# A change to a kernel

A Trainium2 kernel in raw Bass. Each change is traced through the code before it is run; then its result is given, and at the end why.

## The inputs

From the reference program:

~~~python
D_MODEL = 1024
BATCH = 1
SEQ = 512
DEPTH = 1
MIX_WIDTH = D_MODEL
CONV_WIDTH = MIX_WIDTH // 2
CONV_GROUPS = 8
CONV_K = 3
RET_WIDTH = MIX_WIDTH - CONV_WIDTH
RET_HEADS = 4
RET_HEAD_DIM = RET_WIDTH // RET_HEADS
RET_CHUNK = 128
ROPE_BASE = 10000.0
D_FF = 4 * D_MODEL
NORM_EPS = 1e-6
IN_COLS = 3 * CONV_WIDTH + 4 * RET_WIDTH
HEAD_DIM = 64
N_FOX_HEADS = 8
N_DSA_HEADS = 8
N_IDX_HEADS = 4
IDX_DIM = 64
TOPK_MAX = 256
Q_BLOCK = 128
N_BUCKETS = 32
MAX_DISTANCE = 128
D_FF_2 = 4 * D_MODEL
EPS = 1e-6
FOX_W = N_FOX_HEADS * HEAD_DIM
DSA_W = N_DSA_HEADS * HEAD_DIM
SPLIT_SIZES = [
    FOX_W, FOX_W, FOX_W,
    N_FOX_HEADS,
    DSA_W, DSA_W, DSA_W,
    N_IDX_HEADS * IDX_DIM,
    IDX_DIM,
    N_IDX_HEADS,
    D_MODEL, D_MODEL,
]
D_IN = int(sum(SPLIT_SIZES))
SPLIT_POINTS = [int(v) for v in np.cumsum(SPLIT_SIZES)[:-1]]
_drawn_inputs = setup_inputs
def setup_inputs(seed=0):
    out = dict(first_inputs(seed))
    for name, value in second_inputs(seed + 1).items():
        if name != "x":
            out[name + "_2"] = value
    return out
def setup_inputs(seed=0):
    import zlib
    import numpy as np
    out = dict(_drawn_inputs(seed))
    spreads = {}
    factors = {'ret_norm_g': 2.887,
     'g_norm1_2': 5.156,
     'b_forget_2': 7.234,
     'g_norm2_2': 3.928,
     'g_final_2': 2.906}
    for name, (base, spread) in spreads.items():
        noise = np.random.default_rng([zlib.crc32(name.encode()), seed]).standard_normal(out[name].shape)
        drawn = base * np.exp(spread * noise) if base else spread * noise
        out[name] = __import__('jax').numpy.asarray(drawn.astype(out[name].dtype))
    for name, factor in factors.items():
        out[name] = (out[name] * factor).astype(out[name].dtype)
    return out
~~~

## The kernel

This version passes the check below. Parts that the changes do not touch are left out, as marked.

~~~python
from contextlib import ExitStack
import concourse.bass as bass
import numpy as np
from concourse import mybir
F32 = mybir.dt.float32
F32R = mybir.dt.float32r
BF16 = mybir.dt.bfloat16
ALU = mybir.AluOpType
ACT = mybir.ActivationFunctionType
P = 128
T = 512
NT = T // P
D = 1024
KC = D // P
QW = D // 2
NQ = QW // P
DFF = 4 * D
NF = DFF // D
HEADS = 8
HD = 64
IDX_HEADS = 4
TOPK = min(256, T // 4)
EPS = 1e-6
SLOTS = 4
AHEAD = 2
BUCKETS = 32
NREL = T + P
MASKED = -3.0e38
TAKEN = -3.4e38
SA, SB, TR, OU = 4, 5, 6, 7
TURNS = (TR, 3)
W1_CB, W1_CC, W1_CH, W1_RQ, W1_RK, W1_RV, W1_RG = [n * QW for n in range(7)]
SPLITS = [QW] * 3 + [HEADS] + [QW] * 3 + [IDX_HEADS * HD, HD, IDX_HEADS, D, D]
(W2_FQ, W2_FK, W2_FV, W2_F, W2_DQ, W2_DK, W2_DV, W2_QI, W2_KI, W2_WI, W2_GF, W2_GD) = [
    sum(SPLITS[:n]) for n in range(12)]
# ... lines 36 to 38 left out
VAT = {}
_n = 0
for _name, _rows in VECS:
    VAT[_name] = _n
    _n += _rows
NVEC = _n
# ... lines 45 to 51 left out
TAT = {}
# ... lines 53 to 68 left out
    half = P // 2
# ... lines 70 to 78 left out
def selection_plan(shares):
    rounds = [(i, n) for i in range(1, NT) for n in range(TOPK // 8)]
    total = sum(i + 1.5 for i, _ in rounds)
    plan, done, part, upto = [[] for _ in shares], 0.0, 0, shares[0]
    for i, n in rounds:
        while part < len(shares) - 1 and done / total * sum(shares) >= upto:
            part += 1
            upto += shares[part]
        plan[part].append((i, n))
        done += i + 1.5
    return plan
# ... lines 90 to 93 left out
def wait(eng, sem, n):
    if not isinstance(n, int) or n > 0:
        eng.wait_ge(sem, n)
class Stage:
    def __init__(self, before, n, k, dmas=()):
        self.base = [b + (before.n if before and s < before.k else 0)
                     for s, b in enumerate(before.base if before else [1] * SLOTS)]
        self.raws = [b + (16 * before.n * before.dmas[s] if before and s < before.k else 0)
                     for s, b in enumerate(before.raws if before else [0] * SLOTS)]
        self.n, self.k = n, k
        self.dmas = list(dmas) or [1] * SLOTS
    def turn(self, s, i):
        return self.base[s] + i
    def landed(self, s, i):
        return self.raws[s] + 16 * self.dmas[s] * (i + 1)
def build(nc, tab, x, norm1_g, w_in, conv_w, conv_norm_g, ret_norm_g, w_out, norm2_g, w_up, w_down,
          final_norm_g, c_2, w_ada_2, b_ada_2, g_norm1_2, w_in_2, b_forget_2, rel_bias_2,
          w_branch_fox_2, w_branch_dsa_2, w_out_2, g_norm2_2, w_mlp1_2, w_mlp2_2, g_final_2, out):
    ds = bass.ds
    rows = {"norm1_g": norm1_g, "conv_w": conv_w, "conv_norm_g": conv_norm_g, "ret_norm_g": ret_norm_g,
            "norm2_g": norm2_g, "final_norm_g": final_norm_g, "c_2": c_2, "g_norm1_2": g_norm1_2,
            "g_norm2_2": g_norm2_2, "g_final_2": g_final_2, "b_ada_2": b_ada_2}
    st_ret = Stage(None, NQ, 4)
    st_conv = Stage(st_ret, NQ, 3)
# ... lines 118 to 124 stand in the diff
    bias_rows = nc.dram_tensor("bias_rows", [HEADS, P, NREL], F32).ap()
    forget_rows = nc.dram_tensor("forget_rows", [HEADS, T], F32).ap()
    ctx = ExitStack()
    with ctx:
        def sb(name, shape, dt=F32, where=ctx):
            return where.enter_context(nc.sbuf_tensor(name, shape, dt))
        sems = {}
        def sem(name):
            if name not in sems:
                sems[name] = ctx.enter_context(nc.semaphore(name))
# ... lines 135 to 141 stand in the diff
        ident = small[:, TAT["ident"]:TAT["ident"] + P]
        group64 = small[:, TAT["group64"]:TAT["group64"] + P]
# ... lines 144 to 146 left out
        vec = sb("vec", [P, NVEC])
        ada = sb("ada", [P, 6 * KC])
        gain1, gain2 = sb("gain1", [P, KC]), sb("gain2", [P, KC])
        gsq = sb("gsq", [P, KC])
# ... lines 151 to 154 left out
        top8 = sb("top8", [P, 8])
# ... lines 156 to 158 left out
        one = ExitStack()
# ... lines 160 to 174 left out
        prod, ycv = sb("prod", [P, T + 2], where=mix), sb("ycv", [P, T], where=mix)
        r1 = sb("r1", [P, T], where=mix)
        ccs, r1sq = vf, qf
        mix.close()
        adaw = sb("adaw", [P, 2, 6 * D // 4], where=one)
        gones = sb("gones", [P, P], where=one)
        one.close()
        pre = ExitStack()
        vrow = sb("vrow", [NVEC, P], where=pre)
        oneh = sb("oneh", [BUCKETS, NREL], where=pre)
        rbias = sb("rbias", [BUCKETS, HEADS], where=pre)
# ... lines 186 to 197 stand in the diff
        fw = sb("fw", [P, T], where=index)
        index.close()
        prob = sb("prob", [P, 2, T], where=two)
        probt = sb("probt", [P, NT, T], where=two)
        two.close()
        last = ExitStack()
        otok = sb("otok", [P, NT, D], where=last)
        last.close()
        ps = ctx.enter_context(nc.psum_tensor("ps", [P, 8, T], F32))
        raw_ready = [sem(f"raw_ready{s}") for s in range(SLOTS)]
        hi_ready = [sem(f"hi_ready{s}") for s in range(SLOTS)]
        lo_ready = [sem(f"lo_ready{s}") for s in range(SLOTS)]
        used = [sem(f"used{s}") for s in range(SLOTS)]
        bank_free = [sem(f"bank_free{s}") for s in range(SLOTS)]
        block = ctx.enter_context(nc.Block())
        @block.sync
        def _(sp):
            def load(st, s, i, *pairs):
                if st.raws[s] == 0:
                    sp.wait_ge(sem("x_in0"), 16)
                else:
                    sp.wait_ge(raw_ready[s], st.raws[s])
                wait(sp, lo_ready[s], st.turn(s, i))
                dst = raw[:, s, :].rearrange("p (k m) -> p k m", k=KC)
                for cut, src in pairs:
                    sp.dma_start(cut(dst), src).then_inc(raw_ready[s], 16)
            def whole(dst):
                return dst
            def cols(w, at, n=P):
                return w.rearrange("(k p) n -> p k n", p=P)[:, :, ds(at, n)]
# ... lines 228 to 263 left out
            def mlp(st, up, down, with_ada):
                with sp.Fori(0, NF) as q:
                    for d in range(2):
                        with sp.Fori(0, 2) as i:
                            for s in range(4):
                                if d == 0:
                                    src = cols(up, q * D + i * 4 * P + s * P)
                                else:
                                    src = down.rearrange("(q k p) n -> q p k n", q=NF, p=P)[
# ... lines 273 to 275 left out
                                if with_ada and s % 2:
                                    b = s // 2
                                    sp.wait_ge(sem(f"ada_used{b}"), q * 4 + 2 * d + i + 1)
                                    sp.wait_ge(sem("mix_done"), 1)
                                    src = w_ada_2.rearrange("(q k p) n -> q k p n", q=NF, p=P)[
# ... lines 281 to 283 left out
            mlp(st_mlp, w_up, w_down, True)
            load(st_idx, 0, 0, (whole, cols(w_in_2, W2_QI)))
            load(st_idx, 1, 0, (whole, cols(w_in_2, W2_QI + P)))
            load(st_idx, 2, 0, (lambda d: d[:, :, 0:HD], cols(w_in_2, W2_KI, HD)),
                 (lambda d: d[:, :, HD:HD + HEADS], cols(w_in_2, W2_F, HEADS)),
# ... lines 289 to 310 stand in the diff
                     (lambda d: d[:, NQ:KC, :], cols(w_branch_dsa_2, m * P)))
            with sp.Fori(0, KC // 4) as i:
                for s in range(4):
                    load(st_out2, s, i, (whole, cols(w_out_2, i * 4 * P + s * P)))
            mlp(st_mlp2, w_mlp1_2, w_mlp2_2, False)
            for i in range(NT):
                sp.wait_ge(sem("otok0"), i + 1)
                sp.wait_ge(sem("otok1"), i + 1)
                sp.dma_start(out[0, i * P:(i + 1) * P, :], otok[:, i, :]).then_inc(sem("out"), 16)
            sp.wait_ge(sem("out"), 16 * NT)
        @block.gpsimd
        def _(pool):
            for s in range(SLOTS):
                pool.sem_inc(lo_ready[s], 1)
            pool.memset(ones[:], 1.0).then_inc(sem("const"), 1)
            pool.memset(epsc[:], EPS).then_inc(sem("const"), 1)
            def lo(st, s, i):
# ... lines 328 to 334 stand in the diff
                else:
                    with pool.Fori(0, st.n) as i:
                        for s in range(st.k):
                            lo(st, s, i)
        @block.tensor
        def _(pe):
            def unit(st, s, i, r_hi, r_lo, chunk_ready=None, part=(0, KC), cols=P, ks=range(KC), bank=None,
                     opens=True, closes=True):
                bank = s if bank is None else bank
                if opens:
                    pe.wait_ge(lo_ready[s], st.turn(s, i) + 1)
                    wait(pe, bank_free[s], st.turn(s, i))
                last = None
                for k in ks[part[0]:part[1]]:
                    if chunk_ready:
                        chunk_ready(k)
                    c = slice(k * P, k * P + cols)
                    for w, r in ((w_hi, r_hi), (w_hi, r_lo), (w_lo, r_hi)):
                        last = pe.matmul(ps[0:cols, bank, :], w[:, s, c], r[:, k, :],
                                         start=(k == ks[0] and w is w_hi and r is r_hi),
                                         stop=(k == ks[-1] and w is w_lo))
                if closes:
                    last.then_inc(used[s], 1)
# ... lines 358 to 399 left out
            def turn_v(src, dst_sem):
                for i in range(NT):
                    last = pe.transpose(ps[:, TR, i * P:(i + 1) * P], src[:, i * P:(i + 1) * P], ident)
                last.then_inc(sem(dst_sem), 1)
# ... lines 404 to 500 left out
            def ada_columns(m0, m1, done):
                for m in range(m0, m1):
                    last = pe.matmul(ps[:, SB, m:m + 1], acc[:, m * P:(m + 1) * P], ones[:, 0:1], start=True, stop=True)
# ... lines 504 to 519 left out
            def turn_wi():
                pe.wait_ge(sem("fw_ready"), 1)
                for i in range(NT):
                    last = pe.transpose(ps[:, TR, i * 64:i * 64 + 32 + IDX_HEADS],
                                        fw[0:32 + IDX_HEADS, i * P:(i + 1) * P],
                                        ident[0:32 + IDX_HEADS, 0:32 + IDX_HEADS])
                last.then_inc(sem("wi_turned"), 1)
            def idx_scores(n):
# ... lines 528 to 531 left out
                if n >= 2:
                    pe.wait_ge(sem("relu_ready"), n - 1)
                b = HD * (h % 2)
                pe.matmul(ps[:, SA + n % 2, 0:(i + 1) * P], qi[b:b + HD, h // 2, i * P:(i + 1) * P],
# ... lines 536 to 550 stand in the diff
                else:
# ... lines 552 to 582 stand in the diff
                    t_step(p, 2 * a + 1)
# ... lines 584 to 622 stand in the diff
                for b, k0 in ((2, 0), (SA, NQ)):
                    for k in range(k0, k0 + NQ):
                        pe.wait_ge(sem("att_y"), k + 1)
                        c = slice(k * P, (k + 1) * P)
                        for w, r in ((w_hi, y_hi), (w_hi, y_lo), (w_lo, y_hi)):
                            last = pe.matmul(ps[:, b, :], w[:, 2, c], r[:, k, :],
# ... lines 629 to 635 stand in the diff
                unit(st_bra, 1, m, u_hi, u_lo)
                branch(m)
            two_units(st_out2, 0, m_hi, m_lo, lambda k: pe.wait_ge(sem("m_ready"), k + 1))
            for s in range(2, 4):
                unit(st_out2, s, 0, m_hi, m_lo)
# ... lines 641 to 651 left out
            for s in range(4):
                unit(st_mlp2, s, NF * 4 - 1, y_hi, y_lo)
                pe.wait_ge(sem("x_gained"), s + 1)
                for i in range(NT):
                    last = turn_out(s, i)
# ... lines 657 to 666 left out
            for i in range(NT):
                last = pe.matmul(ps[:, 3, i:i + 1], nsq[:, (KC - 1) % 2, i * P:(i + 1) * P], ones[:, 0:1],
# ... lines 669 to 678 left out
        def _(act):
            def ahead(st, s, i):
                t = s + AHEAD
                if t >= st.k:
                    t, i = t - st.k, i + 1
                act.wait_ge(raw_ready[t], st.landed(t, i))
                wait(act, used[t], st.turn(t, i))
                act.activation(w_hi[:, t, :], raw[:, t, :], ACT.Copy).then_inc(hi_ready[t], 1)
# ... lines 687 to 872 left out
            act.activation(ki[HD:P, :], ps[0:HD, 2, :], ACT.Copy).then_inc(sem("ki_ready"), 1)
            act.wait_ge(sem("fw_ready"), 1)
            act.wait_ge(sem("ki_ready"), 2)
            act.sem_inc(bank_free[2], 1)
            for s in range(3):
                act.wait_ge(bank_free[s], st_idx.turn(s, 0) + 1)
                act.sem_inc(sem("qi_ready"), 1)
            act.wait_ge(sem("fgate_abs"), 1)
            act.activation(nt[0:HEADS, 1, :], nt[0:HEADS, 1, :], ACT.Exp, scale=-1.0).then_inc(sem("fgate_exp"), 1)
# ... lines 882 to 884 left out
            def relu(n):
                i = n // IDX_HEADS + 1
                if n == 0:
                    act.wait_ge(sem("x_final"), KC)
                act.wait_ge(sem("idx_s"), n + 1)
                if n >= 2:
# ... lines 891 to 954 stand in the diff
                act.activation(nsq[:, s, :], ps[:, s, :], ACT.Sigmoid).then_inc(sem("gate_ready"), 1)
                act.wait_ge(sem("gate_ready"), 2 * m + s + 1)
                act.sem_inc(bank_free[s], 1)
            def m_round(m):
# ... lines 959 to 970 stand in the diff
            ahead(st_bra, 2, 0)
            m_round(0)
            with act.Fori(1, KC) as m:
                ahead(st_bra, 0, m)
                gate(0, m)
                ahead(st_bra, 1, m)
# ... lines 977 to 995 left out
        def _(dve):
# ... lines 997 to 1012 left out
            def norm(name, gain, shift):
# ... lines 1014 to 1033 left out
                for m in range(KC):
# ... lines 1035 to 1039 left out
                    else:
                        dve.wait_ge(sem("norm_shift"), m + 1)
                        dve.scalar_tensor_tensor(nt[:, m % 3, :], xres[:, m, :], gain(m), nsq[:, m % 2, :],
                                                 ALU.mult, ALU.add).then_inc(sem("norm_t"), 1)
# ... lines 1044 to 1046 left out
            def col(name):
                return lambda m: vec[:, VAT[name] + m:VAT[name] + m + 1]
            for s in range(SLOTS):
                dve.sem_inc(bank_free[s], 1)
            for b in range(2):
                dve.sem_inc(sem(f"ada_used{b}"), 1)
            dve.sem_inc(sem("acc_done"), 1)
# ... lines 1054 to 1060 stand in the diff
            def gained_lo(name, m, at):
                dve.wait_ge(sem("norm_hi"), before(name) + m + 1)
                dve.scalar_tensor_tensor(u_lo[:, m, :], xres[:, m, :], col(at)(m), u_hi[:, m, :],
                                         ALU.mult, ALU.subtract).then_inc(sem("norm_u"), 1)
# ... lines 1065 to 1074 left out
            dve.reciprocal(r1[:], r1[:]).then_inc(sem("norm_rinv"), 1)
# ... lines 1076 to 1153 left out
            def conv(j):
# ... lines 1155 to 1164 left out
                dve.wait_ge(used[2], st_conv.turn(2, j) + 1)
                dve.tensor_tensor(ycv[:], ps[:, 2, :], ycv[:], ALU.mult).then_inc(bank_free[2], 1)
                dve.wait_ge(bank_free[2], st_conv.turn(2, j) + 1)
                dve.tensor_tensor(ycv[:], ycv[:], r1[:], ALU.mult).then_inc(sem("ycv_done"), 1)
            def conv_norm(p):
# ... lines 1170 to 1172 left out
                dve.scalar_tensor_tensor(nt[:, 0, :], ycv[:], vec[:, ds(VAT["conv_norm_g"] + p, 1)], sg[:],
                                         ALU.mult, ALU.mult).then_inc(sem("conv_t"), 1)
                dve.wait_ge(sem("conv_hi"), p + 1)
                dve.tensor_tensor(y_lo[:, ds(p, 1), :], nt[:, 0:1, :], y_hi[:, ds(p, 1), :], ALU.subtract
# ... lines 1177 to 1188 stand in the diff
                conv_norm(j - 1)
                conv(j)
            conv_norm(NQ - 1)
            dve.wait_ge(sem("ycv_ready"), NQ)
            dve.sem_inc(sem("mix_done"), 1)
            def add(st, n, s, i, m, scale, done):
                dve.wait_ge(used[s], st.turn(s, n) + 1)
                dve.wait_ge(bank_free[s], st.turn(s, n))
                dve.scalar_tensor_tensor(xres[:, ds(m, 1), :], ps[:, s:s + 1, :], scale, xres[:, ds(m, 1), :],
                                         ALU.mult, ALU.add).then_inc(sem(done), 1)
                dve.wait_ge(sem(done), i + 1)
                dve.sem_inc(bank_free[s], 1)
# ... lines 1201 to 1234 left out
                    dve.tensor_tensor(gain1[:], gain1[:], vec[:, VAT["final_norm_g"]:VAT["final_norm_g"] + KC],
                                      ALU.mult).then_inc(sem("gains"), 1)
            def mlp(st, name, scale, with_ada, next_norm, factor=None):
# ... lines 1238 to 1290 left out
                with dve.Fori(first, NF - 1) as q:
                    up(q)
                    with dve.Fori(0, 2) as i:
                        down(q, i)
                up(NF - 1)
                clear_total(next_norm)
                for i in range(2):
# ... lines 1298 to 1305 stand in the diff
            norm("n3", lambda m: gain1[:, m:m + 1], shift=0)
            modulation(1)
# ... lines 1308 to 1315 left out
            dve.wait_ge(sem("masks"), 2)
            dve.tensor_copy(sel[:, 0, 0:P], causalb[:]).then_inc(sem("sel_ready"), 1)
# ... lines 1318 to 1320 left out
            dve.tensor_scalar(nt[0:HEADS, 1, :], f, bfor[:, 0:1], None, ALU.add).then_inc(sem("fgate_z"), 1)
            dve.tensor_scalar(nt[0:HEADS, 2, :], f, bfor[:, 0:1], 0.0, ALU.add, ALU.min).then_inc(sem("fgate_z"), 1)
            dve.wait_ge(sem("fgate_z"), 2)
            dve.scalar_tensor_tensor(nt[0:HEADS, 1, :], nt[0:HEADS, 2, :], -2.0, nt[0:HEADS, 1, :],
                                     ALU.mult, ALU.add).then_inc(sem("fgate_abs"), 1)
            dve.memset(nrs[0:HEADS, :], 1.0).then_inc(sem("fgate_abs"), 1)
            dve.wait_ge(sem("wi_turned"), 1)
            for i in range(NT):
                last = dve.tensor_scalar(wtok[:, IDX_HEADS * i:IDX_HEADS * (i + 1)],
                                         ps[:, TR, i * 64 + 32:i * 64 + 32 + IDX_HEADS], IDX_HEADS ** -0.5, None, ALU.mult)
            last.then_inc(sem("wtok_ready"), 1)
# ... lines 1332 to 1336 left out
            dve.tensor_tensor_scan(nt[0:HEADS, 0, :], nrs[0:HEADS, :], nt[0:HEADS, 2, :], 0.0, ALU.mult, ALU.add
                                   ).then_inc(sem("fgate_log"), 1)
            dve.wait_ge(sem("fgate_log"), 2)
# ... lines 1340 to 1348 stand in the diff
                if h == 0:
                    dve.tensor_scalar(wk, nsq[:, n % 2, 0:keys], w, 0.0, ALU.mult, ALU.add).then_inc(sem("idx_acc"), 1)
                else:
                    dve.wait_ge(sem("idx_acc"), n)
                    dve.scalar_tensor_tensor(wk, nsq[:, n % 2, 0:keys], w, wk, ALU.mult, ALU.add
                                             ).then_inc(sem("idx_acc"), 1)
                if h == IDX_HEADS - 1:
# ... lines 1356 to 1370 stand in the diff
                dve.wait_ge(sem("att_exp"), 8 * p + n + 1)
                dve.reciprocal(rinv[:, n:n + 1], rowsum[:, n:n + 1]).then_inc(sem("att_rinv"), 1)
# ... lines 1373 to 1431 stand in the diff
                dve.tensor_tensor(nt[:, 0, :], ps[:, 2, :], nsq[:, 0, :], ALU.mult).then_inc(sem("gated"), 1)
                dve.tensor_tensor(nt[:, 1, :], ps[:, SA, :], nsq[:, 1, :], ALU.mult).then_inc(sem("gated"), 1)
                dve.wait_ge(sem("gated"), 2 * m + 2)
                dve.sem_inc(bank_free[2], 1)
                dve.tensor_tensor(nt[:, 2, :], nt[:, 0, :], nt[:, 1, :], ALU.add).then_inc(sem("merged"), 1)
# ... lines 1437 to 1469 left out
~~~

## The check

Each version is built for the chip and then run in the instruction-level simulator with its race detector on. The run must end, and the outputs must be finite and agree with the reference within bounds. A version can fail by a data race, a semaphore race, a deadlock, NaN or inf, wrong values, a read of memory that it has not written, or a refusal by the build. The simulator fills memory that was never written with NaN and refuses most reads of bytes that still belong to an earlier tile. The race detector takes semaphore waits and drains, with what follows from them, as order. Queue order serves between TensorE's matmuls and transposes, except in the row-tile case below; on another engine it does not order a compute instruction's write after an earlier compute instruction's read, whatever the distance. It also counts as data races, when nothing orders them, two engines on one PSUM bank and 32-partition quadrant, reads included; two matmuls from different row tiles of one tiling mode into one bank and quadrant; and two Pool instructions in which different Q7 cores both read or both write the same 16 partitions, the cores being counted from each operand's start partition. A wait on an engine's compute instruction covers its earlier compute instructions. Most reads of SBUF or PSUM bytes last written under another tensor's name are refused, padding included.

## Change 1, to the kernel above

~~~diff
--- before.py
+++ after.py
@@ -118,7 +118,8 @@
     st_out = Stage(st_conv, KC // 4, 4)
     st_mlp = Stage(st_out, NF * 4, 4)
     st_idx = Stage(st_mlp, 1, 3, [1, 1, 3])
-    st_att = Stage(st_idx, 2 * NQ, 3)
+    st_val = Stage(st_idx, 2, 4)
+    st_att = Stage(st_val, 2 * NQ, 2)
     st_bra = Stage(st_att, KC, 3, [1, 1, 2, 1])
     st_out2 = Stage(st_bra, KC // 4, 4)
     st_mlp2 = Stage(st_out2, NF * 4, 4)
@@ -135,7 +136,12 @@
             return sems[name]
         xres = sb("xres", [P, KC, T])
         u_hi, u_lo = sb("u_hi", [P, KC, T], F32R), sb("u_lo", [P, KC, T], F32R)
-        y_hi, y_lo = sb("y_hi", [P, KC, T], F32R), sb("y_lo", [P, KC, T], F32R)
+        y_hi = sb("y_hi", [P, KC, T], F32R)
+        scores = ExitStack()
+        sb("y_lo_front", [P, NQ, T], where=scores)
+        work = sb("work", [P, NT - 1, T], where=scores)
+        scores.close()
+        y_lo = sb("y_lo", [P, KC, T], F32R)
         raw = sb("raw", [P, SLOTS, KC * P])
         w_hi, w_lo = sb("w_hi", [P, SLOTS, KC * P], F32R), sb("w_lo", [P, SLOTS, KC * P], F32R)
         small = sb("small", [P, SMALL])
@@ -186,12 +192,12 @@
         pre.close()
         two = ExitStack()
         merge = ExitStack()
-        ftab, btab = sb("ftab", [P, HEADS, T], where=merge), sb("btab", [P, HEADS, T], where=merge)
+        vtoks = sb("vtoks", [P, 2, NT, QW], where=merge)
+        q_up, q_dn = sb("q_up", [P, 4, T], F32R, where=merge), sb("q_dn", [P, 4, T], F32R, where=merge)
         merge.close()
         m_hi, m_lo = sb("m_hi", [P, KC, T], F32R, where=two), sb("m_lo", [P, KC, T], F32R, where=two)
-        qa, ka = sb("qa", [P, T], where=two), sb("ka", [P, T], where=two)
-        va, vatok = sb("va", [P, T], where=two), sb("vatok", [P, NT, P], where=two)
-        work = sb("work", [P, NT - 1, T], where=two)
+        k_both = sb("k_both", [P, 4, T], F32R, where=two)
+        tab2 = sb("tab2", [P, 4, T], where=two)
         sel = sb("sel", [P, NT, T], BF16, where=two)
         index = ExitStack()
         qi, ki = sb("qi", [P, 2, T], where=index), sb("ki", [P, T], where=index)
@@ -289,22 +295,35 @@
                  (lambda d: d[:, :, HD + 32:HD + 32 + IDX_HEADS], cols(w_in_2, W2_WI, IDX_HEADS)))
             sp.wait_ge(sem("ada_sum"), 2)
             sp.wait_ge(sem("brow_out"), 16 * NQ)
-            sp.dma_start(btab[:], bass.AP(bias_rows.tensor, P - 1, [[NREL - 1, P], [P * NREL, HEADS], [1, T]])
-                         ).then_inc(sem("btab_in"), 16)
-            def att_loads(g, at3, n, slots=range(3)):
-                for s in slots:
-                    load(st_att, s, n, (whole, cols(w_in_2, at3[s] + g * P)))
-            att_loads(0, (W2_FV, W2_FQ, W2_FK), 0)
-            att_loads(1, (W2_FV, W2_FQ, W2_FK), 1, (0, 1))
+            def value_loads(r, at):
+                for s in range(SLOTS):
+                    load(st_val, s, r, (lambda d: d.rearrange("p k m -> p (k m)").rearrange("p (k m) -> p k m", k=2),
+                                        w_in_2.rearrange("(k p) n -> p k n", p=P)[:, 2 * s:2 * s + 2, at:at + QW]))
+            def att_loads(g):
+                at_q, at_k = (W2_FQ, W2_FK) if g < NQ else (W2_DQ, W2_DK)
+                load(st_att, 0, g, (whole, cols(w_in_2, at_q + g % NQ * P)))
+                load(st_att, 1, g, (whole, cols(w_in_2, at_k + g % NQ * P)))
+            def tab_load(p):
+                if p >= 2:
+                    sp.wait_ge(sem("att_logit"), 8 * (p - 1))
+                dst = tab2[:, 2 * (p % 2):2 * (p % 2) + 2, :]
+                if p < NQ:
+                    src = bass.AP(forget_rows.tensor, 2 * p * T, [[0, P], [T, 2], [1, T]])
+                else:
+                    src = bass.AP(bias_rows.tensor, P - 1 + 2 * (p - NQ) * P * NREL,
+                                  [[NREL - 1, P], [P * NREL, 2], [1, T]])
+                sp.dma_start(dst, src).then_inc(sem("tab_in"), 16)
+            value_loads(0, W2_FV)
+            value_loads(1, W2_DV)
+            att_loads(0)
             sp.wait_ge(sem("forget_out"), 16)
-            sp.dma_start(ftab[:], bass.AP(forget_rows.tensor, 0, [[0, P], [T, HEADS], [1, T]])
-                         ).then_inc(sem("ftab_in"), 16)
-            att_loads(1, (W2_FV, W2_FQ, W2_FK), 1, (2,))
-            with sp.Fori(2, NQ) as g:
-                att_loads(g, (W2_FV, W2_FQ, W2_FK), g)
-            with sp.Fori(0, NQ) as g:
-                att_loads(g, (W2_DV, W2_DQ, W2_DK), NQ + g)
-            with sp.Fori(0, KC) as m:
+            tab_load(0)
+            tab_load(1)
+            for g in range(1, 2 * NQ):
+                att_loads(g)
+                if g >= 2:
+                    tab_load(g)
+            for m in range(KC):
                 load(st_bra, 0, m, (whole, cols(w_in_2, W2_GF + m * P)))
                 load(st_bra, 1, m, (whole, cols(w_in_2, W2_GD + m * P)))
                 load(st_bra, 2, m, (lambda d: d[:, 0:NQ, :], cols(w_branch_fox_2, m * P)),
@@ -328,7 +347,7 @@
                 pool.wait_ge(hi_ready[s], st.turn(s, i) + 1)
                 pool.tensor_tensor(w_lo[:, s, :], raw[:, s, :], w_hi[:, s, :], ALU.subtract
                                    ).then_inc(lo_ready[s], 1)
-            for st in (st_ret, st_conv, st_out, st_mlp, st_idx, st_att, st_bra, st_out2, st_mlp2):
+            for st in (st_ret, st_conv, st_out, st_mlp, st_idx, st_val, st_att, st_bra, st_out2, st_mlp2):
                 if st.n == 1:
                     for s in range(st.k):
                         lo(st, s, 0)
@@ -536,15 +555,16 @@
                           ki[b:b + HD, 0:(i + 1) * P], start=True, stop=True).then_inc(sem("idx_s"), 1)
             def s_step(p, n, dsa):
                 i, hh = n // 2, n % 2
-                b = HD * hh
                 if n == 0:
-                    pe.wait_ge(sem("att_qk"), 2 * p + 2)
+                    pe.wait_ge(sem("q_ready"), 2 * p + 3)
+                    pe.wait_ge(sem("k_ready"), 2 * p + 2)
                 if n >= 2:
                     pe.wait_ge(sem("att_logit"), 8 * p + n - 1)
                 keys = (i + 1) * P
-                bank = SA + n % 2
-                pe.matmul(ps[:, bank, 0:keys], qa[b:b + HD, i * P:(i + 1) * P], ka[b:b + HD, 0:keys],
-                          start=True, stop=False)
+                bank, at = SA + hh, 2 * (p % 2) + hh
+                q = slice(i * P, (i + 1) * P)
+                pe.matmul(ps[:, bank, 0:keys], q_up[:, at, q], k_both[:, at, 0:keys], start=True, stop=False)
+                pe.matmul(ps[:, bank, 0:keys], q_dn[:, at, q], k_both[:, at, 0:keys], start=False, stop=False)
                 if dsa:
                     pe.wait_ge(sem("sel_ready"), i + 1)
                     last = pe.matmul(ps[:, bank, 0:keys], identb[:], sel[:, i, 0:keys], start=False, stop=True)
@@ -552,31 +572,33 @@
                     last = pe.matmul(ps[:, bank, keys - P:keys], identb[:], causalb[:], start=False, stop=True)
                 last.then_inc(sem("att_s"), 1)
             def t_step(p, n):
-                i = n // 2
+                i, hh = n // 2, n % 2
                 pe.wait_ge(sem("att_prob"), 8 * p + n + 1)
-                if n == 0:
-                    pe.wait_ge(sem("vatok_ready"), p + 1)
-                elif n >= 2:
-                    pe.wait_ge(sem("att_probt"), 8 * p + n - 1)
+                wait(pe, sem(f"probt_ready{hh}"), NT * p + i)
                 for j in range(i + 1):
-                    last = pe.transpose(ps[:, TURNS[n % 2], j * P:(j + 1) * P], prob[:, n % 2, j * P:(j + 1) * P], ident)
+                    last = pe.transpose(ps[:, TURNS[hh], j * P:(j + 1) * P], prob[:, hh, j * P:(j + 1) * P], ident)
                 last.then_inc(sem("att_t"), 1)
             def pv(p, i):
-                pe.wait_ge(sem("att_probt"), 8 * p + 2 * i + 2)
+                pe.wait_ge(sem("probt_ready0"), NT * p + i + 1)
+                pe.wait_ge(sem("probt_ready1"), NT * p + i + 1)
+                if i == 0:
+                    wait(pe, sem("att_y"), p)
                 for j in range(i + 1):
                     for hh in range(2):
                         b = HD * hh
-                        last = pe.matmul(ps[b:b + HD, OU, i * P:(i + 1) * P], vatok[:, j, b:b + HD],
+                        last = pe.matmul(ps[b:b + HD, OU, i * P:(i + 1) * P],
+                                         vtoks[:, p // NQ, j, p % NQ * P + b:p % NQ * P + b + HD],
                                          probt[:, 2 * (i % 2) + hh, j * P:(j + 1) * P], start=(j == 0), stop=(j == i))
                 last.then_inc(sem("att_o"), 1)
-            def att(st, units, p, dsa):
-                def half():
-                    if units:
-                        units.pop(0)()
-                half()
+            def att(pieces, p, dsa):
+                def piece():
+                    pieces.pop(0)()
+                piece()
+                if p > 0:
+                    pv(p - 1, NT - 1)
                 s_step(p, 0, dsa)
                 s_step(p, 1, dsa)
-                half()
+                piece()
                 for a in range(3):
                     t_step(p, 2 * a)
                     s_step(p, 2 * a + 2, dsa)
@@ -584,39 +606,57 @@
                     s_step(p, 2 * a + 3, dsa)
                     if a >= 1:
                         pv(p, a - 1)
-                    half()
+                    piece()
                 t_step(p, 6)
                 t_step(p, 7)
                 pv(p, 2)
-                half()
-                pv(p, 3)
-            def halves(st, g, n=3):
-                def one_half(s, h):
-                    return lambda: unit(st, s, g, u_hi, u_lo, part=(h * KC // 2, (h + 1) * KC // 2),
-                                        opens=(h == 0), closes=(h == 1))
-                return [one_half(s, h) for s in range(n) for h in range(2)]
-            def turn_va(g):
-                pe.wait_ge(sem("va_ready"), g + 1)
-                turn_v(va, "va_turned")
+                piece()
+            def thirds(st, g):
+                def one(s, k0, k1):
+                    return lambda: unit(st, s, g, u_hi, u_lo, part=(k0, k1), opens=(k0 == 0), closes=(k1 == KC))
+                return [one(s, k0, k1) for s in range(2) for k0, k1 in ((0, 3), (3, 6), (6, KC))]
+            def value_slot(r, s, between=None):
+                pe.wait_ge(lo_ready[s], st_val.turn(s, r) + 1)
+                if s == 0:
+                    for i in range(NT):
+                        pe.wait_ge(bank_free[i], st_val.turn(i, r))
+                def block(kk, i):
+                    k = 2 * s + kk
+                    t, c = slice(i * P, (i + 1) * P), slice(kk * QW, (kk + 1) * QW)
+                    for u, w in ((u_hi, w_hi), (u_hi, w_lo), (u_lo, w_hi)):
+                        last = pe.matmul(ps[:, i, :], u[:, k, t], w[:, s, c],
+                                         start=(k == 0 and u is u_hi and w is w_hi), stop=(k == KC - 1 and u is u_lo))
+                    return last
+                if s < SLOTS - 1:
+                    for kk in range(2):
+                        for i in range(NT):
+                            last = block(kk, i)
+                        if kk == 1:
+                            last.then_inc(used[s], 1)
+                        if between:
+                            between()
+                else:
+                    for i in range(NT):
+                        block(0, i)
+                        block(1, i).then_inc((sem("values"), used[s])[i == NT - 1], 1)
+                        if between and i % 2:
+                            between()
             n = 0
-            for a, half in enumerate(halves(st_att, 0)):
-                half()
-                if a == 0:
-                    turn_wi()
+            def two_scores():
+                nonlocal n
                 for _ in range(2):
                     idx_scores(n)
                     n += 1
-            pe.wait_ge(sem("wtok_ready"), 1)
-            turn_va(0)
-            pe.wait_ge(sem("relu_ready"), NT * (NT - 1))
-            with pe.Fori(1, NQ) as g:
-                att(st_att, halves(st_att, g), g - 1, False)
-                turn_va(g)
-            att(st_att, halves(st_att, NQ), NQ - 1, False)
-            turn_va(NQ)
-            with pe.Fori(NQ + 1, 2 * NQ) as g:
-                att(st_att, halves(st_att, g), g - 1, True)
-                turn_va(g)
+            value_slot(0, 0)
+            turn_wi()
+            for s in range(1, SLOTS):
+                value_slot(0, s, two_scores)
+            for s in range(SLOTS):
+                value_slot(1, s)
+            for s in range(2):
+                unit(st_att, s, 0, u_hi, u_lo)
+            for g in range(1, 2 * NQ):
+                att(thirds(st_att, g), g - 1, g > NQ)
             def branch(m):
                 pe.wait_ge(lo_ready[2], st_bra.turn(2, m) + 1)
                 wait(pe, bank_free[2], st_bra.turn(2, m))
@@ -629,7 +669,8 @@
                                              start=(k == k0 and w is w_hi and r is y_hi),
                                              stop=(k == k0 + NQ - 1 and w is w_lo))
                 last.then_inc(used[2], 1)
-            att(st_bra, halves(st_bra, 0, 2), 2 * NQ - 1, True)
+            att(thirds(st_bra, 0), 2 * NQ - 1, True)
+            pv(2 * NQ - 1, NT - 1)
             branch(0)
             with pe.Fori(1, KC) as m:
                 unit(st_bra, 0, m, u_hi, u_lo)
@@ -891,64 +932,86 @@
                     act.wait_ge(sem("idx_acc"), n - 1)
                 act.activation(nsq[:, n % 2, 0:(i + 1) * P], ps[:, SA + n % 2, 0:(i + 1) * P], ACT.Relu,
                                scale=HD ** -0.5).then_inc(sem("relu_ready"), 1)
-            def va_evac(g):
-                act.wait_ge(used[0], st_att.turn(0, g) + 1)
-                wait(act, sem("va_turned"), g)
-                act.activation(va[:], ps[:, 0, :], ACT.Copy).then_inc(sem("va_ready"), 1)
-                act.wait_ge(sem("va_ready"), g + 1)
-                act.sem_inc(bank_free[0], 1)
-            def qk_evac(s, g):
-                act.wait_ge(used[s], st_att.turn(s, g) + 1)
-                wait(act, sem("att_s"), 8 * g)
-                act.activation((qa, ka)[s - 1][:], ps[:, s, :], ACT.Copy).then_inc(sem("att_qk"), 1)
-                act.wait_ge(sem("att_qk"), 2 * g + s)
-                act.sem_inc(bank_free[s], 1)
-            def vatok_evac(g):
-                act.wait_ge(sem("va_turned"), g + 1)
-                act.activation(vatok[:].rearrange("p a b -> p (a b)"), ps[:, TR, :], ACT.Copy
-                               ).then_inc(sem("vatok_ready"), 1)
+            def value_evac(r):
+                for i in range(NT):
+                    if i < NT - 1:
+                        act.wait_ge(sem("values"), (NT - 1) * r + i + 1)
+                    else:
+                        act.wait_ge(used[SLOTS - 1], st_val.turn(SLOTS - 1, r) + 1)
+                    act.activation(vtoks[:, r, i, :], ps[:, i, :], ACT.Copy).then_inc(bank_free[i], 1)
+            def q_hi(g, dup):
+                at = 2 * (g % 2)
+                if not dup:
+                    act.wait_ge(used[0], st_att.turn(0, g) + 1)
+                    act.activation(q_up[0:HD, at, :], ps[0:HD, 0, :], ACT.Copy).then_inc(sem("q_hi"), 1)
+                    act.activation(q_up[HD:P, at + 1, :], ps[HD:P, 0, :], ACT.Copy).then_inc(sem("q_hi"), 1)
+                else:
+                    act.activation(q_up[HD:P, at, :], ps[0:HD, 0, :], ACT.Copy).then_inc(sem("q_hi"), 1)
+                    act.activation(q_up[0:HD, at + 1, :], ps[HD:P, 0, :], ACT.Copy).then_inc(sem("q_hi"), 1)
+            def k_hi(g):
+                at = 2 * (g % 2)
+                act.wait_ge(used[1], st_att.turn(1, g) + 1)
+                act.activation(k_both[0:HD, at, :], ps[0:HD, 1, :], ACT.Copy).then_inc(sem("k_hi"), 1)
+                act.activation(k_both[HD:P, at + 1, :], ps[HD:P, 1, :], ACT.Copy).then_inc(sem("k_hi"), 1)
             def exps(p, a):
                 for n in (2 * a, 2 * a + 1):
                     keys = (n // 2 + 1) * P
                     act.wait_ge(sem("att_logit"), 8 * p + n + 1)
                     act.activation(prob[:, n % 2, 0:keys], prob[:, n % 2, 0:keys], ACT.Exp, bias=mneg[:, n:n + 1],
                                    scale=-1.0, accum_out=rowsum[:, n:n + 1]).then_inc(sem("att_exp"), 1)
+            def turned_odd(p, i):
+                keys = (i + 1) * P
+                act.wait_ge(sem("att_t"), 8 * p + 2 * i + 2)
+                wait(act, sem("att_o"), NT * p + i - 1)
+                act.activation(probt[:, 2 * (i % 2) + 1, 0:keys], ps[:, TURNS[1], 0:keys], ACT.Copy
+                               ).then_inc(sem("probt_ready1"), 1)
             def y_evac(p):
                 act.wait_ge(sem("att_o"), NT * p + NT)
                 act.activation(y_hi[:, ds(p, 1), :], ps[:, OU:OU + 1, :], ACT.Copy).then_inc(sem("att_hi"), 1)
             n = 0
-            for s in range(3):
-                ahead(st_att, s, 0)
+            def four_relus():
+                nonlocal n
                 for _ in range(4):
                     relu(n)
                     n += 1
                     if n == 2:
                         act.wait_ge(sem("forget_ready"), 1)
                         act.dma_start(forget_rows, nt[0:HEADS, 1, :]).then_inc(sem("forget_out"), 16)
-                if s == 0:
-                    va_evac(0)
-                else:
-                    qk_evac(s, 0)
-            vatok_evac(0)
-            def att_group(g):
+            ahead(st_val, 0, 0)
+            ahead(st_val, 1, 0)
+            four_relus()
+            ahead(st_val, 2, 0)
+            four_relus()
+            ahead(st_val, 3, 0)
+            four_relus()
+            ahead(st_val, 0, 1)
+            value_evac(0)
+            ahead(st_val, 1, 1)
+            ahead(st_val, 2, 1)
+            ahead(st_val, 3, 1)
+            value_evac(1)
+            q_hi(0, False)
+            q_hi(0, True)
+            ahead(st_att, 0, 0)
+            k_hi(0)
+            ahead(st_att, 1, 0)
+            for g in range(1, 2 * NQ):
                 p = g - 1
+                if p > 0:
+                    y_evac(p - 1)
+                exps(p, 0)
+                exps(p, 1)
+                turned_odd(p, 0)
+                exps(p, 2)
+                turned_odd(p, 1)
+                q_hi(g, False)
+                q_hi(g, True)
+                exps(p, 3)
+                turned_odd(p, 2)
                 ahead(st_att, 0, g)
-                exps(p, 0)
-                va_evac(g)
-                exps(p, 1)
+                turned_odd(p, 3)
+                k_hi(g)
                 ahead(st_att, 1, g)
-                exps(p, 2)
-                exps(p, 3)
-                ahead(st_att, 2, g)
-                qk_evac(1, g)
-                qk_evac(2, g)
-                y_evac(p)
-                vatok_evac(g)
-            with act.Fori(1, NQ) as g:
-                att_group(g)
-            att_group(NQ)
-            with act.Fori(NQ + 1, 2 * NQ) as g:
-                att_group(g)
             def gate(s, m):
                 act.wait_ge(used[s], st_bra.turn(s, m) + 1)
                 wait(act, sem("merged"), m)
@@ -959,12 +1022,17 @@
                 act.wait_ge(sem("merged"), m + 1)
                 act.activation(m_hi[:, ds(m, 1), :], nt[:, 2:3, :], ACT.Copy).then_inc(sem("m_hi"), 1)
             p = 2 * NQ - 1
+            y_evac(p - 1)
             exps(p, 0)
             ahead(st_bra, 0, 0)
             exps(p, 1)
+            turned_odd(p, 0)
             exps(p, 2)
+            turned_odd(p, 1)
+            exps(p, 3)
+            turned_odd(p, 2)
             ahead(st_bra, 1, 0)
-            exps(p, 3)
+            turned_odd(p, 3)
             y_evac(p)
             gate(0, 0)
             gate(1, 0)
@@ -1054,7 +1122,7 @@
             dve.wait_ge(sem("small_in"), 16)
             dve.tensor_copy(identb[:], ident).then_inc(sem("masks"), 1)
             dve.tensor_copy(causalb[:], small[:, TAT["causal"]:TAT["causal"] + P]).then_inc(sem("masks"), 1)
-            dve.memset(prod[:, 0:2], 0.0).then_inc(sem("prod_zero"), 1)
+            dve.memset(prod[:, 0:2], 0.0).then_inc(sem("masks"), 1)
             dve.wait_ge(sem("gain_turned"), 1)
             dve.tensor_copy(vec[:, 0:KC], ps[:, KC - 1, 0:KC]).then_inc(sem("gain_ready"), 1)
             dve.wait_ge(sem("gain_ready"), 1)
@@ -1177,12 +1245,12 @@
                                   ).then_inc(sem("ycv_ready"), 1)
             ret_decay(NQ - 1)
             dve.wait_ge(sem("vf_turned"), NQ)
-            dve.tensor_tensor(r1sq[:], r1[:], r1[:], ALU.mult).then_inc(sem("r1sq"), 1)
-            dve.wait_ge(sem("r1sq"), 1)
+            dve.tensor_tensor(r1sq[:], r1[:], r1[:], ALU.mult).then_inc(sem("squares"), 1)
+            dve.wait_ge(sem("squares"), 1)
             conv_in(0)
             ret_norm(NQ - 1)
             ret_lo(NQ - 1)
-            dve.wait_ge(sem("prod_zero"), 1)
+            dve.wait_ge(sem("masks"), 3)
             conv(0)
             with dve.Fori(1, NQ) as j:
                 conv_in(j)
@@ -1298,8 +1366,8 @@
                     down(NF - 1, i, True)
             dve.wait_ge(sem("brow_out"), 16 * NQ)
             dve.tensor_tensor(gsq[:], vec[:, VAT["final_norm_g"]:VAT["final_norm_g"] + KC],
-                              vec[:, VAT["final_norm_g"]:VAT["final_norm_g"] + KC], ALU.mult).then_inc(sem("gsq"), 1)
-            dve.wait_ge(sem("gsq"), 1)
+                              vec[:, VAT["final_norm_g"]:VAT["final_norm_g"] + KC], ALU.mult).then_inc(sem("squares"), 1)
+            dve.wait_ge(sem("squares"), 2)
             dve.tensor_scalar(gones[:], ones[:], gsq[:, KC - 1:KC], None, ALU.mult).then_inc(sem("gones"), 1)
             mlp(st_mlp, "mlp", None, True, "n3", factor=nrs)
             dve.wait_ge(sem("gains"), 2)
@@ -1340,9 +1408,27 @@
             dve.tensor_scalar(nt[0:HEADS, 1, :], nt[0:HEADS, 0, :], -(HD ** 0.5), None, ALU.mult
                               ).then_inc(sem("forget_ready"), 1)
             dve.wait_ge(sem("wtok_ready"), 1)
+            dve.memset(q_dn[HD:P, 0:4:2, :].bitcast(F32), 0.0)
+            dve.memset(q_dn[0:HD, 1:4:2, :].bitcast(F32), 0.0).then_inc(sem("q_ready"), 1)
+            plan = selection_plan((5.5, 5.5, 5.5, 5.5, 78) + (1,) * 16)
+            def rounds(part):
+                for i, n in plan[part]:
+                    if n == 0:
+                        dve.wait_ge(sem("iscore"), i)
+                    wk = work[:, i - 1, 0:(i + 1) * P]
+                    r = (TOPK // 8) * (i - 1) + n
+                    dve.max(top8[:], wk).then_inc(sem("selection"), 1)
+                    dve.wait_ge(sem("selection"), 2 * r + 1)
+                    dve.match_replace(wk, top8[:], wk, TAKEN).then_inc(sem("selection"), 1)
+                    dve.wait_ge(sem("selection"), 2 * r + 2)
+                    if n == TOPK // 8 - 1:
+                        dve.tensor_scalar(sel[:, i, 0:(i + 1) * P], wk, 0.5 * (MASKED + TAKEN), MASKED,
+                                          ALU.is_gt, ALU.mult).then_inc(sem("sel_ready"), 1)
             for n in range(IDX_HEADS * (NT - 1)):
                 i, h = n // IDX_HEADS + 1, n % IDX_HEADS
                 keys = (i + 1) * P
+                if n > IDX_HEADS and n % 2 == 0:
+                    rounds((n - IDX_HEADS) // 2 - 1)
                 w = wtok[:, IDX_HEADS * i + h:IDX_HEADS * i + h + 1]
                 dve.wait_ge(sem("relu_ready"), n + 1)
                 wk = work[:, i - 1, 0:keys]
@@ -1356,15 +1442,21 @@
                     dve.wait_ge(sem("idx_acc"), n + 1)
                     d = work[:, i - 1, keys - P:keys]
                     dve.tensor_tensor(d, d, causalb[:], ALU.add).then_inc(sem("iscore"), 1)
-            def logits(p, n, tab_at):
+            def logits(p, n):
                 keys = (n // 2 + 1) * P
+                if n == 0:
+                    dve.wait_ge(sem("tab_in"), 16 * (p + 1))
                 dve.wait_ge(sem("att_s"), 8 * p + n + 1)
                 if n >= 2:
                     dve.wait_ge(sem("att_t"), 8 * p + n - 1)
                 else:
                     wait(dve, sem("att_t"), 8 * p)
+                if p < NQ:
+                    tab = tab2[:, 2 * (p % 2) + n % 2, 0:keys]
+                else:
+                    tab = tab2[:, 2 * (p % 2) + n % 2, T - keys:T]
                 dve.tensor_tensor_reduce(prob[:, n % 2, 0:keys], ps[:, SA + n % 2, 0:keys],
-                                         tab_at(p, n % 2, keys), -(HD ** -0.5), -MASKED, ALU.add, ALU.min,
+                                         tab, -(HD ** -0.5), -MASKED, ALU.add, ALU.min,
                                          mneg[:, n:n + 1]).then_inc(sem("att_logit"), 1)
             def weights(p, n):
                 keys = (n // 2 + 1) * P
@@ -1373,59 +1465,58 @@
                 dve.wait_ge(sem("att_rinv"), 8 * p + n + 1)
                 dve.tensor_scalar(prob[:, n % 2, 0:keys], prob[:, n % 2, 0:keys], rinv[:, n:n + 1], None, ALU.mult
                                   ).then_inc(sem("att_prob"), 1)
-            def turned(p, n):
-                i, keys = n // 2, (n // 2 + 1) * P
-                dve.wait_ge(sem("att_t"), 8 * p + n + 1)
-                if n % 2 == 0:
-                    wait(dve, sem("att_o"), NT * p + i - 1)
-                dve.tensor_copy(probt[:, 2 * (i % 2) + n % 2, 0:keys], ps[:, TURNS[n % 2], 0:keys]
-                                ).then_inc(sem("att_probt"), 1)
+            def turned_even(p, i):
+                keys = (i + 1) * P
+                dve.wait_ge(sem("att_t"), 8 * p + 2 * i + 1)
+                wait(dve, sem("att_o"), NT * p + i - 1)
+                dve.tensor_copy(probt[:, 2 * (i % 2), 0:keys], ps[:, TURNS[0], 0:keys]
+                                ).then_inc(sem("probt_ready0"), 1)
             def y_lows(p):
                 dve.wait_ge(sem("att_hi"), p + 1)
                 dve.tensor_tensor(y_lo[:, ds(p, 1), :], ps[:, OU:OU + 1, :], y_hi[:, ds(p, 1), :], ALU.subtract
                                   ).then_inc(sem("att_y"), 1)
-            def fox_tab(p, hh, keys):
-                return ftab[:, 2 * p + hh, 0:keys]
-            def dsa_tab(p, hh, keys):
-                return btab[:, 2 * (p - NQ) + hh, T - keys:T]
-            plan = selection_plan((0, 2, 0, 2, 0, 1, 0, 2, 4) * NQ)
-            def rounds(part):
-                for i, n in plan[part]:
-                    wk = work[:, i - 1, 0:(i + 1) * P]
-                    r = (TOPK // 8) * (i - 1) + n
-                    dve.max(top8[:], wk).then_inc(sem("selection"), 1)
-                    dve.wait_ge(sem("selection"), 2 * r + 1)
-                    dve.match_replace(wk, top8[:], wk, TAKEN).then_inc(sem("selection"), 1)
-                    dve.wait_ge(sem("selection"), 2 * r + 2)
-                    if n == TOPK // 8 - 1:
-                        dve.tensor_scalar(sel[:, i, 0:(i + 1) * P], wk, 0.5 * (MASKED + TAKEN), MASKED,
-                                          ALU.is_gt, ALU.mult).then_inc(sem("sel_ready"), 1)
-            def att(p, tab_at, select=False):
+            def q_lows(g):
+                at = 2 * (g % 2)
+                dve.wait_ge(sem("q_hi"), 4 * g + 4)
+                dve.tensor_tensor(q_dn[0:HD, at, :], ps[0:HD, 0, :], q_up[0:HD, at, :], ALU.subtract
+                                  ).then_inc(sem("q_ready"), 1)
+                dve.tensor_tensor(q_dn[HD:P, at + 1, :], ps[HD:P, 0, :], q_up[HD:P, at + 1, :], ALU.subtract
+                                  ).then_inc(sem("q_ready"), 1)
+                dve.wait_ge(sem("q_ready"), 2 * g + 3)
+                dve.sem_inc(bank_free[0], 1)
+            def k_lows(g):
+                at = 2 * (g % 2)
+                dve.wait_ge(sem("k_hi"), 2 * g + 2)
+                dve.tensor_tensor(k_both[HD:P, at, :], ps[0:HD, 1, :], k_both[0:HD, at, :], ALU.subtract
+                                  ).then_inc(sem("k_ready"), 1)
+                dve.tensor_tensor(k_both[0:HD, at + 1, :], ps[HD:P, 1, :], k_both[HD:P, at + 1, :], ALU.subtract
+                                  ).then_inc(sem("k_ready"), 1)
+                dve.wait_ge(sem("k_ready"), 2 * g + 2)
+                dve.sem_inc(bank_free[1], 1)
+            def att(p):
+                g = p + 1
                 for a in range(4):
+                    logits(p, 2 * a)
                     if a > 0:
-                        turned(p, 2 * a - 2)
-                    logits(p, 2 * a, tab_at)
-                    if a > 0:
-                        turned(p, 2 * a - 1)
-                    logits(p, 2 * a + 1, tab_at)
-                    if select:
-                        rounds(9 * p + 2 * a)
+                        turned_even(p, a - 1)
+                    logits(p, 2 * a + 1)
+                    if a == 0 and p > 0:
+                        y_lows(p - 1)
+                    if a == 3 and g < 2 * NQ:
+                        q_lows(g)
+                    if p < NQ:
+                        rounds(5 + 4 * p + a)
                     weights(p, 2 * a)
                     weights(p, 2 * a + 1)
-                    if select:
-                        rounds(9 * p + 2 * a + 1)
-                turned(p, 6)
-                turned(p, 7)
-                if select:
-                    rounds(9 * p + 8)
-                y_lows(p)
-            dve.wait_ge(sem("iscore"), NT - 1)
-            dve.wait_ge(sem("ftab_in"), 16)
-            for p in range(NQ):
-                att(p, fox_tab, True)
-            dve.wait_ge(sem("btab_in"), 16)
-            for p in range(NQ, 2 * NQ):
-                att(p, dsa_tab)
+                turned_even(p, 3)
+                if g < 2 * NQ:
+                    k_lows(g)
+            rounds(4)
+            q_lows(0)
+            k_lows(0)
+            for p in range(2 * NQ):
+                att(p)
+            y_lows(2 * NQ - 1)
             def merge_branches(m):
                 dve.wait_ge(used[2], st_bra.turn(2, m) + 1)
                 dve.wait_ge(sem("gate_ready"), 2 * m + 2)
~~~

### Trace

Step 1. Hunks in order.
- Stages: `st_val` (n=2, k=4) is added before `st_att`, which drops to k=2.
- `work` moves under `y_lo`, behind an 8 KiB `y_lo_front`.
- `ftab`/`btab` become `vtoks`, `q_up`, `q_dn`. `qa`, `ka`, `va`, `vatok` become `k_both`. `tab2` (8 KiB) takes the old place of `work`.
- Sync: value loads, per-pair attention loads, `tab_load` on `tab_in`.
- Pool: `st_val` joins its list.
- PE: split-precision scores, `value_slot` into banks 0-3, `thirds`, `pv(p-1, 3)` moved into the next group.
- ACT: `value_evac`, `q_hi`, `k_hi`, `turned_odd`.
- DVE: `masks`/`squares` replace three semaphores; `q_dn` memsets; the selection plan and its calls; `logits`, `turned_even`, `q_lows`, `k_lows`.

Step 2. Stage counts. Does dropping slot 2 from `st_att` upset later bases? `Stage` adds `before.n` only for `s < before.k`, so slots 0-3 get +2 from `st_val` and slots 0-1 get +8 from `st_att`. `value_evac` increments `bank_free[i]` once per i and r, giving 2 each. `q_lows` and `k_lows` give 8 each on slots 0 and 1. `value_slot` increments `used[s]` once per slot and r. The counts agree.

Step 3. `ahead` for the new stages. `ahead(st_val, 0, 0)` serves slot 2. `ahead(st_val, 2, 1)` wraps to slot 0, i=2, which equals `st_att` slot 0, i=0, both at 16 per load. `ahead(st_att, 0, g)` serves slot 0, g+1; at g=7 that is `st_bra` slot 0. The first two `st_val` slots depend on calls in lines left out. No mismatch is visible.

Step 4. Space. The first part of `two` is 16+8+8 = 32 KiB, as before. `k_both` is 8 KiB, like the four it replaces, and `tab2` is 2 KiB more than `work`. `y_lo_front` plus `work` is 8+6 = 14 KiB, inside the 16 KiB of `y_lo`. The total cannot be formed, since many allocations are left out.

Step 5. `work` under `y_lo` rows 4-6. Could `y_lows(4)` overwrite `work` while selection still reads it? `y_lows(4)` waits `att_hi` 5. ACT reaches that after `att_o` 20, which follows `s_step(4, 6)` waiting `sel_ready` 4, the last selection output. That chain orders it.

Step 6. `value_slot`. Slot s holds rows k = 2s and 2s+1 as two 512-wide blocks, and `c` selects them. `start` is true only at k=0 on the first pair, per bank. `values` rises 3 per r, matching `(NT - 1) * r + i + 1`. `two_scores` runs twice in each of slots 1, 2 and 3, which is 12 heads; `four_relus` three times is 12. These agree.

Step 7. Score operands. `q_up[:, at]` holds the high part in both halves, `k_both` holds high and low, and `q_dn` holds low and zero, so the two matmuls give hi·hi + hi·lo + lo·hi. The zero halves come from the two memsets, with `q_ready` 1. `q_lows(g)` raises it to 2g+3, what `s_step` waits for. In `k_lows` only one input is in SBUF. The operands hold up.

Step 8. Selection plan, numerically. `TOPK = min(256, 512 // 4)` = 128, so there are 16 rounds for each i in 1..3. `total` = 16 × (2.5 + 3.5 + 4.5) = 168. The shares sum to 4×5.5 + 78 + 16 = 116, in 21 parts numbered 0 to 20. For i=1, round n starts at scaled progress 2.5n × 116/168 = 1.726n.
- Part 0, below 5.5: n = 0..3 (n=3 at 5.18).
- Part 1, below 11: n = 4..6 (n=6 at 10.36).
- Part 2, below 16.5: n = 7..9 (n=9 at 15.54).
- Part 3, below 22: n = 10..12 (n=12 at 20.71).
- Part 4 begins at n=13 (22.44).

Step 9. Is every part called? In the index loop, `if n > IDX_HEADS and n % 2 == 0: rounds((n - IDX_HEADS) // 2 - 1)` with n in 0..11 and `IDX_HEADS` 4:
- n=4 is excluded by the strict comparison.
- n=6 gives part 0, n=8 part 1, n=10 part 2.
- n=12 does not exist.

After the loop comes `rounds(4)`. Inside `att`, `rounds(5 + 4 * p + a)` for p in 0..3 covers 5 to 20. Part 3 is never called, although it holds rounds (1, 10), (1, 11) and (1, 12).

Step 10. What the gap does. Each round adds 2 to `selection`. Parts 0 to 2 run 10 rounds, so `selection` is 20. The first round of part 4 is (1, 13), so `r` = 16·0 + 13 = 13. `dve.max` raises `selection` to 21, and then `dve.wait_ge(sem("selection"), 2 * r + 1)` asks for 27. The printed increments of `selection` are all in `rounds`, on DVE itself, behind this wait. DVE stops for ever, before `q_lows(0)`. PE then waits in `s_step(0, 0)` for `q_ready` 3, and ACT waits for `att_logit` in `exps`. No other engine can release it.

Step 11. `tab_in`. `tab_load(0)` and `tab_load(1)` are issued with no wait between them, and `logits(0, 0)` waits only for 16. The Trainium skill's DMA page says that two DMAs in flight on one semaphore can fill a count before the first has landed, and nothing on the sync queue waits for `tab_in`. The wait for `tab_in` sits in `att(0)`, behind `rounds(4)`, so it is never reached.

Step 12. Attention waits, had DVE gone on. `t_step(p, 2)` needs `probt_ready0` 4p+1 from `turned_even(p, 0)`, which DVE reaches after `logits(p, 2)`; `s_step(p, 2)` precedes it on PE. `q_lows(g)` needs `q_hi`, which ACT issues after `exps(p, 2)`. `pv(p, 0)` waits `att_y` p, so bank 7 is not overwritten early. No further cycle appears.

Step 13. Renamed semaphores. `masks` reaches 3 from DVE alone, before `conv(0)`; `squares` goes 1, then 2, on one engine. Both close.

Step 14. Weighing. The skipped part 3 stops DVE on every schedule at `rounds(4)`, waiting for 27 with 21 in hand. The `tab_in` wait lies later. The forecast is a hang.

Verdict before the run: it deadlocks (chance of passing: 2 in 100).

### Result

The version deadlocked.

~~~text
DeadlockException: Deadlock detected!
simulate(): machine quiescent with 49 timeline(s) still parked — deadlock:
  core 0 I-3057: parked on SemWait { wait: SyncWait { sync_type: semaphore, id: 116, ant_name: Some("bank_free0"), wait_mode: sem_ge_imm, wait_value: Some(31), wait_reg: None }, receive_overhead_ns: 29 }
  core 0 I-428: parked on SemWait { wait: SyncWait { sync_type: semaphore, id: 138, ant_name: Some("att_logit"), wait_mode: sem_ge_imm, wait_value: Some(8), wait_reg: None }, receive_overhead_ns: 0 }
  core 0 I-6040: parked on SemWait { wait: SyncWait { sync_type: semaphore, id: 138, ant_name: Some("att_logit"), wait_mode: sem_ge_imm, wait_value: Some(1), wait_reg: None }, receive_overhead_ns: 8 }
[cut]
~~~

## Trying a fix

Step 10 found it. `bank_free0` 31 is PE's `unit(st_att, 0, 1)`, ahead of `s_step(0, 0)`; `att_logit` 8 is `tab_load(2)`, 1 is `exps(0, 0)`. DVE's wait is cut. Part 3 must run before `rounds(4)`, and step 11's `tab_in` loads are ordered too.

~~~diff
--- before.py
+++ after.py
@@ -305,4 +305,5 @@
                 load(st_att, 1, g, (whole, cols(w_in_2, at_k + g % NQ * P)))
             def tab_load(p):
+                wait(sp, sem("tab_in"), 16 * p)
                 if p >= 2:
                     sp.wait_ge(sem("att_logit"), 8 * (p - 1))
@@ -1512,4 +1513,5 @@
                 if g < 2 * NQ:
                     k_lows(g)
+            rounds(3)
             rounds(4)
             q_lows(0)
~~~

With `rounds(3)` the count reaches 26 before round 13, whose `max` makes the awaited 27. `q_lows(0)` then frees bank 0. Each table load now starts after all earlier ones have landed, so no increment can fill an earlier count. Neither line adds a tensor or semaphore, and the new sync wait depends only on issued loads. The attention path may still hide a race or wrong values. Chance of passing: 83 in 100.

The patched version passed the check.

The run confirms that calling `rounds(3)` ends the deadlock and that the attention path behind it passes; the patched version was not run on a chip. It cures the fault and keeps the whole change. The `tab_in` wait was not tested alone, so its need is not proven by this run; it gives up the overlap of table loads 0 and 1. The code shows no further skipped part.

## Why change 1 failed

`rounds(part)` must be called for every part that holds rounds, in order, because `r` is an absolute round number and its waits count every earlier round. The rule comes from the code. Before the change, `rounds(9 * p + 2 * a)`, the call with one more and `rounds(9 * p + 8)` covered all 36 parts in order. A chip would hang too: by the code, no other printed line increments `selection`.

The trace in hindsight. The forecast was right; steps 8 to 10 decided it, and their counts hold.

Step 10, "PE then waits in `s_step(0, 0)` for `q_ready` 3", is false. The `piece()` before it opens a `st_att` unit, which waits for `bank_free[0]`.

In step 11 the second load's increments are ordered neither after the wait for 16 nor after the first load's increments, but before that wait DVE has waited for `k_hi`, which ACT raises only once a later load on the same sync queue has landed. The failing version stopped before their wait, and the patched version orders them. The DMA page's warning about two DMAs in flight on one semaphore still stands as a general caution.

Step 3 left the first two `st_val` slots to lines left out; the parked waits, already inside `st_att`, show that the value stage was completed.

To carry over. When a change cuts numbered work into parts called from several places, list the part indices that each call site really produces and confirm that no part which holds work is skipped or out of order, above all where a wait counts absolute round numbers.
